# Transformer layer: two gated FFNs around retention and attention heads

A Trainium2 kernel in Tile, and a series of changes to it. Each change is traced through the code, then its result is given.

The kernel keeps activations transposed, as eight [128, 512] tiles, and runs a gated FFN, a mixing stage with four retention heads and eight attention heads, and a second gated FFN. Each fp32 operand of the large matmuls is split into a high and a low F32R part, and `mm3` accumulates three products in PSUM on TensorE. ScalarE does most copies and the table functions, VectorE the low parts and most elementwise work, GpSimd some SBUF-only products, and the sync queue most loads. Nearly all working tiles share tag `s` of pool `sp`, weights pass through the rings `raw`, `wh` and `wl`, and the eight PSUM banks are divided over tags `p`, `s`, `t` and `o`. Order comes from the tracked accesses to each tile and from slot release; `issue_after` additionally keeps `Ln` and `Exp` behind their table load.

## The inputs

The reference program's inputs, by name, type and shape:

~~~text
x: float32 [1, 512, 1024]
ffn1_norm_w: float32 [1, 1024]
ffn1_w_gate: float32 [1, 1024, 2816]
ffn1_w_up: float32 [1, 1024, 2816]
ffn1_w_down: float32 [1, 2816, 1024]
mix_norm_w: float32 [1, 1024]
w_in: float32 [1, 1024, 3584]
ret_out_beta: float32 [1, 512]
q_norm_w: float32 [1, 64]
k_norm_w: float32 [1, 64]
att_out_beta: float32 [1, 512]
w_out: float32 [1, 1024, 1024]
ffn2_norm_w: float32 [1, 1024]
ffn2_w_gate: float32 [1, 1024, 2816]
ffn2_w_up: float32 [1, 1024, 2816]
ffn2_w_down: float32 [1, 2816, 1024]
~~~

## The kernel

This version passes the check below.

~~~python
from contextlib import ExitStack
import concourse.bass as bass
import concourse.tile as tile
from concourse import mybir
from concourse._compat import with_exitstack
F32 = mybir.dt.float32
F32R = mybir.dt.float32r
AF = mybir.ActivationFunctionType
OP = mybir.AluOpType
S = 512
D = 1024
KB = 8
F = 2816
FB = 22
RH, RD = 4, 128
AH, AD = 8, 64
EPS = 1e-6
NT = S // 128
@with_exitstack
def tile_layer(ctx: ExitStack, tc: tile.TileContext, x_t, cols_in, wg1, wu1, wd1, w_int, w_inn,
               w_o, wg2, wu2, wd2, ctab, rtab, atab, out):
    nc = tc.nc
    const = ctx.enter_context(tc.tile_pool(name="const", bufs=1))
    sp = ctx.enter_context(tc.tile_pool(name="sp", bufs=74))
    wp = ctx.enter_context(tc.tile_pool(name="wp", bufs=4))
    cp = ctx.enter_context(tc.tile_pool(name="cp", bufs=16))
    dp = ctx.enter_context(tc.tile_pool(name="dp", bufs=1, space=bass.MemoryType.DRAM))
    pp = ctx.enter_context(tc.tile_pool(name="pp", bufs=1, space=bass.MemoryType.PSUM))
    BANKS = {"p": 2, "s": 2, "t": 3, "o": 1}
    def slot(dt=F32, shape=(128, 512)):
        return sp.tile(list(shape), dt, name="s", tag="s")
    def bank(tag):
        return pp.tile([128, 512], F32, name=tag, tag=tag, bufs=BANKS[tag])
    def col(n):
        return cp.tile([128, n], F32, name="c", tag="c")
    def f32(ap):
        return ap.bitcast(F32)
    cols = const.tile([128, 34], F32, name="cols")
    nc.sync.dma_start(cols, cols_in)
    NW = [cols[:, 8 * i:8 * i + 8] for i in range(3)]
    BETA_R, BETA_A = cols[:, 24:28], cols[:, 28:32]
    QW, KW = cols[:, 32:33], cols[:, 33:34]
    ct = const.tile([128, 6, 128], F32, name="ct")
    IDENT, MASKT, ROT, HEADM, EVENM, ODDM = (ct[:, i, :] for i in range(6))
    ones_d = const.tile([128, 128], F32, name="ones_d")
    nc.vector.memset(ones_d, 1.0 / D)
    ones_r = const.tile([128, 128], F32, name="ones_r")
    nc.vector.memset(ones_r, 1.0 / RD)
    epsc = const.tile([128, 1], F32, name="epsc")
    nc.vector.memset(epsc, EPS)
    zeroc = const.tile([128, 1], F32, name="zeroc")
    nc.vector.memset(zeroc, 0.0)
    def split_w(src, shape):
        n = shape[1] * shape[2]
        raw = wp.tile([128, 1024], F32, name="raw", tag="raw")
        h = wp.tile([128, 1024], F32R, name="wh", tag="wh")
        lo = wp.tile([128, 1024], F32R, name="wl", tag="wl")
        nc.sync.dma_start(raw[:, :n].rearrange("p (a b) -> p a b", a=shape[1]), src)
        nc.scalar.activation(h[:, :n], raw[:, :n], AF.Copy)
        nc.vector.tensor_sub(lo[:, :n], raw[:, :n], f32(h[:, :n]))
        r = lambda t: t[:, :n].rearrange("p (a b) -> p a b", a=shape[1])
        return r(h), r(lo)
    def mm3(ps, wh, wl, xh, xl, start, stop):
        nc.tensor.matmul(ps, wh, xh, start=start, stop=False)
        nc.tensor.matmul(ps, wh, xl, start=False, stop=False)
        nc.tensor.matmul(ps, wl, xh, start=False, stop=stop)
    def split(src, n=512, h=None, lo=None):
        h = slot(F32R) if h is None else h
        lo = slot(F32R) if lo is None else lo
        nc.scalar.activation(h[:, :n], src, AF.Copy)
        nc.vector.tensor_sub(lo[:, :n], src, f32(h[:, :n]))
        return h, lo
    tables = [None]
    def logs_and_exps():
        pre = nc.scalar.preload_act_table_set("natural_log_exp_and_others")
        tc.keep_in_program_order(pre)
        tables[0] = pre.ins
    def ln_exp(*args, **kwargs):
        with tc.issue_after(tables[0]):
            nc.scalar.activation(*args, **kwargs)
    def rsqrt(v):
        y, a = slot(), slot()
        ln_exp(y, v, AF.Ln)
        ln_exp(y, y, AF.Exp, scale=-0.5)
        nc.scalar.activation(a, y, AF.Square)
        nc.vector.scalar_tensor_tensor(a, a, -0.5, v, op0=OP.mult, op1=OP.mult)
        nc.vector.scalar_tensor_tensor(a, a, 1.5, y, op0=OP.add, op1=OP.mult)
        return a
    class Stream:
        def __init__(self, nw):
            self.nw, self.parts, self.ssq = nw, [], None
        def add(self, kb, x):
            w = self.nw[:, kb:kb + 1]
            h, lo = slot(F32R), slot(F32R)
            nc.scalar.activation(h, x, AF.Copy, scale=w)
            nc.vector.scalar_tensor_tensor(lo, x, w, f32(h), op0=OP.mult, op1=OP.subtract)
            self.parts.append((h, lo))
            sq = slot()
            nc.scalar.activation(sq, x, AF.Square)
            if self.ssq is None:
                self.ssq = sq
            else:
                nc.gpsimd.tensor_add(self.ssq, self.ssq, sq)
        def stats(self):
            ps = bank("o")
            nc.tensor.matmul(ps, ones_d, self.ssq, start=True, stop=True)
            v = slot()
            logs_and_exps()
            nc.vector.tensor_scalar(v, ps, EPS, None, op0=OP.add)
            self.v, self.r = v, rsqrt(v)
    def ffn(st, x, wg, wu, wd, nxt):
        hs = []
        for fb in range(FB):
            ps = []
            for w, tag in ((wg, "p"), (wu, "s")):
                wh, wl = split_w(w[fb], (128, 8, 128))
                p = bank(tag)
                for kb in range(KB):
                    xh, xl = st.parts[kb]
                    mm3(p, wh[:, kb], wl[:, kb], xh, xl, kb == 0, kb == KB - 1)
                ps.append(p)
            if fb == 0:
                st.stats()
            g, u = slot(), slot()
            nc.vector.tensor_mul(g, ps[0], st.r)
            nc.scalar.activation(g, g, AF.Silu)
            nc.vector.tensor_mul(u, ps[1], st.r)
            nc.vector.tensor_mul(g, g, u)
            hs.append(split(g))
        for db in range(KB):
            p = bank("ps"[db % 2])
            for f0 in range(0, FB, 8):
                n = min(8, FB - f0)
                wh, wl = split_w(wd[db, :, f0:f0 + n, :], (128, n, 128))
                for j in range(n):
                    fb = f0 + j
                    mm3(p, wh[:, j], wl[:, j], hs[fb][0], hs[fb][1], fb == 0, fb == FB - 1)
            y = slot()
            nc.vector.scalar_tensor_tensor(y, p, 0.5, x[db], op0=OP.mult, op1=OP.add)
            x[db] = y
            nxt(db, y)
    x = []
    s1 = Stream(NW[0])
    for kb in range(KB):
        t = slot()
        nc.sync.dma_start(t, x_t[kb])
        x.append(t)
        s1.add(kb, t)
    nc.sync.dma_start(ct, ctab)
    s2 = Stream(NW[1])
    ffn(s1, x, wg1, wu1, wd1, s2.add)
    saved = dp.tile([KB, 128, S], F32, name="saved")
    for kb in range(KB):
        nc.gpsimd.dma_start(saved[kb], x[kb])
    s2.stats()
    V, R = s2.v, s2.r
    pt = bank("o")
    for t in range(NT):
        nc.tensor.transpose(pt[:, t * 128:(t + 1) * 128], R[:, t * 128:(t + 1) * 128], IDENT)
    rc, rc2 = col(4), col(4)
    nc.vector.tensor_copy(rc, pt[:, ::128])
    nc.vector.tensor_mul(rc2, rc, rc)
    def proj(c):
        wh, wl = split_w(w_int[c], (128, 8, 128))
        p = bank("p")
        for kb in range(KB):
            xh, xl = s2.parts[kb]
            mm3(p, wh[:, kb], wl[:, kb], xh, xl, kb == 0, kb == KB - 1)
        return p
    gates = []
    for h in range(RH):
        p = proj(8 + h)
        g = slot()
        nc.vector.tensor_mul(g, p, R)
        nc.scalar.activation(g, g, AF.Silu)
        gates.append(g)
    logs_and_exps()
    def natural(c0):
        ps = [bank("t") for _ in range(3)] + [bank("o")]
        for c in range(4):
            wh, wl = split_w(w_inn[c0 + c], (128, 2, 512))
            for a in range(2):
                kb = 2 * c + a
                xh, xl = s2.parts[kb]
                for t in range(NT):
                    ts = slice(t * 128, (t + 1) * 128)
                    nc.tensor.matmul(ps[t], xh[:, ts], wh[:, a], start=kb == 0, stop=False)
                    nc.tensor.matmul(ps[t], xh[:, ts], wl[:, a], start=False, stop=False)
                    nc.tensor.matmul(ps[t], xl[:, ts], wh[:, a], start=False, stop=kb == KB - 1)
        return ps
    rv, va = [], []
    def ret_v():
        for t, p in enumerate(natural(4)):
            h, lo = slot(F32R), slot(F32R)
            nc.scalar.activation(h, p, AF.Copy, scale=rc2[:, t:t + 1])
            nc.vector.scalar_tensor_tensor(lo, p, rc2[:, t:t + 1], f32(h), op0=OP.mult, op1=OP.subtract)
            rv.append((h, lo))
    def att_v():
        for t, p in enumerate(natural(0)):
            va.append([])
            for half in range(2):
                h, lo = slot(F32R, (128, 2, 192)), slot(F32R, (128, 2, 192))
                nc.gpsimd.memset(f32(h[:, :, 64:128]), 0.0)
                nc.gpsimd.memset(f32(lo[:, :, 64:128]), 0.0)
                src = p[:, half * 256:half * 256 + 256].rearrange("p (a e d) -> p a e d", a=2, e=2)
                for e in range(2):
                    ho, l_o = h[:, :, 128 * e:128 * e + 64], lo[:, :, 128 * e:128 * e + 64]
                    nc.scalar.activation(ho, src[:, :, e, :], AF.Copy, scale=rc[:, t:t + 1])
                    nc.vector.scalar_tensor_tensor(l_o, src[:, :, e, :], rc[:, t:t + 1], f32(ho),
                                                   op0=OP.mult, op1=OP.subtract)
                va[t].append((h, lo))
    mix = [None] * 8
    def ret_qk(h):
        res = []
        for i in range(2):
            p = proj(4 * i + h)
            cs, sn = slot(), slot()
            nc.sync.dma_start(cs, rtab[h, i, 0])
            nc.sync.dma_start(sn, rtab[h, i, 1])
            sw = slot()
            nc.scalar.activation(sw[0:64], p[64:128], AF.Copy)
            nc.scalar.activation(sw[64:128], p[0:64], AF.Copy)
            nc.gpsimd.tensor_mul(sw, sw, sn)
            nc.vector.tensor_mul(cs, p, cs)
            nc.gpsimd.tensor_add(cs, cs, sw)
            res.append(split(cs))
        return res
    def ret_attend(h, qk):
        (qh, ql), (kh, kl) = qk
        sb = [bank("t") for _ in range(3)]
        place = [(0, 0), (1, 0), (2, 0), (1, 384)]
        ah = [slot(F32R) for _ in range(3)]
        al = [slot(F32R) for _ in range(3)]
        for j in range(NT):
            b, c = place[j]
            n = S - 128 * j
            js = slice(128 * j, 128 * j + 128)
            mm3(sb[b][:, c:c + n], kh[:, js], kl[:, js], qh[:, 128 * j:], ql[:, 128 * j:], True, True)
            ad = sp.tile([128, 128], F32, name="ad", tag="ad", bufs=2)
            nc.vector.tensor_mul(ad, sb[b][:, c:c + 128], MASKT)
            nc.vector.tensor_copy(ah[b][:, c:c + 128], ad)
            nc.vector.tensor_sub(al[b][:, c:c + 128], ad, f32(ah[b][:, c:c + 128]))
            if n > 128:
                o = slice(c + 128, c + n)
                nc.scalar.activation(ah[b][:, o], sb[b][:, o], AF.Copy)
                nc.vector.tensor_sub(al[b][:, o], sb[b][:, o], f32(ah[b][:, o]))
        po = bank("o")
        hs = slice(128 * h, 128 * h + 128)
        for j in range(NT):
            b, c = place[j]
            n = S - 128 * j
            vh, vl = rv[j]
            mm3(po[:, 128 * j:], vh[:, hs], vl[:, hs], ah[b][:, c:c + n], al[b][:, c:c + n],
                j == 0, j == NT - 1)
        sq = slot()
        nc.scalar.activation(sq, po, AF.Square)
        pm = bank("s")
        nc.tensor.matmul(pm, ones_r, sq, start=True, stop=True)
        m = slot()
        nc.vector.scalar_tensor_tensor(m, V, EPS, pm, op0=OP.mult, op1=OP.add)
        r = rsqrt(m)
        nc.gpsimd.tensor_mul(r, r, gates[h])
        o = slot()
        nc.vector.scalar_tensor_tensor(o, po, BETA_R[:, h:h + 1], r, op0=OP.mult, op1=OP.mult)
        mix[h] = split(o)
    acs, asn, mask = slot(), slot(), slot()
    nc.sync.dma_start(acs, atab[0])
    nc.sync.dma_start(asn, atab[1])
    nc.sync.dma_start(mask, atab[2])
    def att_qk(pr):
        res = []
        for i, w in ((0, QW), (1, KW)):
            p = proj(12 + 4 * i + pr)
            sq = slot()
            nc.scalar.activation(sq, p, AF.Square)
            pm = bank("s")
            nc.tensor.matmul(pm, HEADM, sq, start=True, stop=True)
            m = slot()
            nc.vector.scalar_tensor_tensor(m, V, EPS, pm, op0=OP.mult, op1=OP.add)
            r = rsqrt(m)
            q = slot()
            nc.vector.scalar_tensor_tensor(q, p, w, r, op0=OP.mult, op1=OP.mult)
            pr_ = bank("s")
            nc.tensor.matmul(pr_, ROT, q, start=True, stop=True)
            t = slot()
            nc.vector.tensor_mul(t, pr_, asn)
            nc.gpsimd.tensor_mul(q, q, acs)
            nc.gpsimd.tensor_add(q, q, t)
            res.append(split(q))
        return res
    def att_attend(pr, qk):
        (qh, ql), (kh, kl) = qk
        sums = col(8)
        po = bank("o")
        for half in range(2):
            nb = half + 1
            for e in range(2):
                ds = slice(64 * e, 64 * e + 64)
                pts = [bank("t") for _ in range(nb)]
                for ii in range(2):
                    i = 2 * half + ii
                    n = 128 * (i + 1)
                    ps = bank("s")
                    qs = slice(128 * i, 128 * i + 128)
                    mm3(ps[:, :n], qh[ds, qs], ql[ds, qs], kh[ds, :n], kl[ds, :n], True, True)
                    sm = slot()
                    mx, nm = col(1), col(1)
                    nc.vector.tensor_tensor_reduce(out=sm[:, :n], in0=ps[:, :n], in1=mask[:, S - n:],
                                                   scale=1.0, scalar=-1e30, op0=OP.add, op1=OP.max,
                                                   accum_out=mx)
                    nc.vector.tensor_scalar(nm, mx, -0.125, None, op0=OP.mult)
                    ln_exp(sm[:, :n], sm[:, :n], AF.Exp, scale=0.125, bias=nm,
                           accum_out=sums[:, 2 * i + e:2 * i + e + 1])
                    for j in range(i + 1):
                        b, c = divmod(j, 2)
                        o = 256 * c + 128 * (ii if j < 2 * half + 1 else 0)
                        nc.tensor.transpose(pts[b][:, o:o + 128], sm[:, 128 * j:128 * j + 128], IDENT)
                parts = []
                for b in range(nb):
                    n = 384 if b == nb - 1 else 512
                    h, lo = slot(F32R), slot(F32R)
                    nc.scalar.activation(h[:, :n], pts[b][:, :n], AF.Copy)
                    nc.vector.tensor_sub(lo[:, :n], pts[b][:, :n], f32(h[:, :n]))
                    parts.append((h, lo))
                vs = slice(64 * e, 64 * e + 128)
                for j in range(2 * nb):
                    b, c = divmod(j, 2)
                    n = 256 if j < 2 * half + 1 else 128
                    vh, vl = va[j][pr // 2]
                    h, lo = parts[b]
                    mm3(po[:, 256 * nb - n:256 * nb], vh[:, pr % 2, vs], vl[:, pr % 2, vs],
                        h[:, 256 * c:256 * c + n], lo[:, 256 * c:256 * c + n],
                        e == 0 and j == 0, e == 1 and j == 2 * nb - 1)
        sq = slot()
        nc.scalar.activation(sq, po, AF.Square)
        pm = bank("s")
        nc.tensor.matmul(pm, HEADM, sq, start=True, stop=True)
        pl = bank("s")
        m = slot()
        nc.vector.tensor_copy(m.rearrange("p (a d) -> p a d", d=64),
                              sums.unsqueeze(2).to_broadcast([128, 8, 64]))
        for i in range(NT):
            qs = slice(128 * i, 128 * i + 128)
            nc.tensor.transpose(pl[:, qs], m[:, qs], IDENT)
        m = slot()
        nc.scalar.activation(m, pl, AF.Square)
        nc.vector.scalar_tensor_tensor(m, m, EPS, pm, op0=OP.mult, op1=OP.add)
        r = rsqrt(m)
        o = slot()
        nc.vector.scalar_tensor_tensor(o, po, BETA_A[:, pr:pr + 1], r, op0=OP.mult, op1=OP.mult)
        mix[4 + pr] = split(o)
    qa = att_qk(0)
    att_v()
    qr = ret_qk(0)
    for u in range(4):
        att_attend(u, qa)
        if u == 0:
            ret_v()
        if u < 3:
            qa = att_qk(u + 1)
        ret_attend(u, qr)
        if u < 3:
            qr = ret_qk(u + 1)
    s3 = Stream(NW[2])
    order = [4, 0, 5, 1, 6, 2, 7, 3]
    for db in range(KB):
        t = slot()
        nc.gpsimd.dma_start(t, saved[db])
        wh, wl = split_w(w_o[db], (128, 8, 128))
        p = bank("p")
        for n, kb in enumerate(order):
            mm3(p, wh[:, kb], wl[:, kb], mix[kb][0], mix[kb][1], n == 0, n == KB - 1)
        y = slot()
        nc.vector.tensor_add(y, p, t)
        x[db] = y
        s3.add(db, y)
    ffn(s3, x, wg2, wu2, wd2, lambda db, y: nc.sync.dma_start(out[db], y))
def _tables(np):
    f32, f64 = np.float32, np.float64
    def angles(theta, rot):
        half = rot // 2
        inv = f32(theta) ** (-np.arange(half, dtype=f32) * f32(2.0) / f32(rot))
        return np.arange(S, dtype=f32)[None, :] * inv.astype(f32)[:, None]
    ident = np.eye(128, dtype=f32)
    j, i = np.meshgrid(np.arange(128), np.arange(128), indexing="ij")
    maskt = (i >= j).astype(f32)
    rot = np.zeros((128, 128), f32)
    for h in range(2):
        for d in range(8):
            rot[64 * h + 8 + d, 64 * h + d] = 1.0
            rot[64 * h + d, 64 * h + 8 + d] = 1.0
    headm = np.kron(np.eye(2), np.full((64, 64), 1.0 / AD)).astype(f32)
    evenm, oddm = np.zeros((128, 128), f32), np.zeros((128, 128), f32)
    evenm[:64, :64] = 1.0 / AD
    evenm[64, :64] = EPS
    oddm[64:, 64:] = 1.0 / AD
    oddm[0, 64:] = EPS
    ctab = np.stack([ident, maskt, rot, headm, evenm, oddm], axis=1)
    a = angles(10000.0, RD).astype(f64)
    cos, sin = np.concatenate([np.cos(a)] * 2), np.concatenate([-np.sin(a), np.sin(a)])
    t = np.arange(S, dtype=f64)
    rtab = np.zeros((RH, 2, 2, 128, S), f32)
    for h in range(RH):
        lg = np.log(1.0 - 2.0 ** (-5.0 - h))
        for n, g in enumerate((np.exp(lg * t), np.exp(-lg * t) * RD ** -0.5)):
            rtab[h, n, 0] = cos * g
            rtab[h, n, 1] = sin * g
    a = angles(500000.0, 16).astype(f64)
    acos, asin = np.ones((128, S), f64), np.zeros((128, S), f64)
    for h in range(2):
        acos[64 * h:64 * h + 16] = np.concatenate([np.cos(a)] * 2)
        asin[64 * h:64 * h + 16] = np.concatenate([-np.sin(a), np.sin(a)])
    mask = np.zeros((128, S), f32)
    mask[:, 384:] = np.where(j >= i, 0.0, -1e30)
    atab = np.stack([acos.astype(f32), asin.astype(f32), mask])
    return ctab, rtab, atab
def kernel(**inputs):
    import numpy as np
    import concourse.bacc as _bacc
    import concourse.tile as _tile
    from concourse import mybir as _mybir
    from concourse.bass_utils import run_bass_kernel_spmd as _run
    a = {k: np.asarray(v) for k, v in inputs.items()}
    c = np.ascontiguousarray
    def by_out(w):
        k, n = w.shape
        return c(w.reshape(k // 128, 128, n // 128, 128).transpose(2, 1, 0, 3))
    def columns(v):
        return v.reshape(-1, 128).T
    w_in = a["w_in"][0]
    tcols = np.concatenate([w_in[:, 0:512], w_in[:, 512:1024], w_in[:, 1536:2048],
                            w_in[:, 2048:2560], w_in[:, 2560:3072]], axis=1)
    def by_in(w):
        return w.reshape(4, 2, 128, 512).transpose(0, 2, 1, 3)
    ctab, rtab, atab = _tables(np)
    q_w, k_w = a["q_norm_w"][0], a["k_norm_w"][0]
    arrays = {
        "x_t": c(a["x"][0].T).reshape(KB, 128, S),
        "cols": c(np.concatenate([columns(a["ffn1_norm_w"][0]), columns(a["mix_norm_w"][0]),
                                  columns(a["ffn2_norm_w"][0]), columns(a["ret_out_beta"][0]),
                                  columns(a["att_out_beta"][0]),
                                  columns(np.concatenate([q_w, q_w])),
                                  columns(np.concatenate([k_w, k_w]))], axis=1)),
        "wg1": by_out(a["ffn1_w_gate"][0]), "wu1": by_out(a["ffn1_w_up"][0]),
        "wd1": by_out(a["ffn1_w_down"][0]),
        "w_int": by_out(tcols),
        "w_inn": c(np.concatenate([by_in(w_in[:, 3072:3584]), by_in(w_in[:, 1024:1536])])),
        "w_o": by_out(a["w_out"][0]),
        "wg2": by_out(a["ffn2_w_gate"][0]), "wu2": by_out(a["ffn2_w_up"][0]),
        "wd2": by_out(a["ffn2_w_down"][0]),
        "ctab": c(ctab), "rtab": rtab, "atab": atab,
    }
    nc = _bacc.Bacc("TRN2", target_bir_lowering=False, num_devices=1)
    args = [nc.dram_tensor(f"in_{n}_dram", v.shape, _mybir.dt.from_np(v.dtype), kind="ExternalInput").ap()
            for n, v in arrays.items()]
    args.append(nc.dram_tensor("out_0_dram", (KB, 128, S), _mybir.dt.float32, kind="ExternalOutput").ap())
    with _tile.TileContext(nc) as tc:
        tile_layer(tc, *args)
    r = _run(nc, [{f"in_{n}_dram": v for n, v in arrays.items()}], core_ids=[0])
    got = r.results[0]["out_0_dram"]
    return c(got.reshape(D, S).T).reshape(1, S, D)
~~~

## The check

Each version is built for the chip and then run in the instruction-level simulator with its race detector on. The run must end, and the outputs must be finite and agree with the reference within bounds. A version can fail by a data race (a PSUM bank conflict among them), a semaphore race, a deadlock, NaN or inf, wrong values, a read of memory that it has not written, or a refusal by the build. The simulator fills memory that was never written with NaN and refuses most reads of bytes that still belong to an earlier tile. Tile gives a tile its slot at its first write; tiles of one tag take their slots in the order in which the code first writes them, while other ready work may be reordered; a deadlock over slots is found when the kernel is built.

## Change 1, to the kernel above

~~~diff
--- before.py
+++ after.py
@@ -21,7 +21,8 @@
                w_o, wg2, wu2, wd2, ctab, rtab, atab, out):
     nc = tc.nc
     const = ctx.enter_context(tc.tile_pool(name="const", bufs=1))
-    sp = ctx.enter_context(tc.tile_pool(name="sp", bufs=74))
+    NS, NRAW, NSPLIT = 80, 3, 3
+    sp = ctx.enter_context(tc.tile_pool(name="sp", bufs=NS))
     wp = ctx.enter_context(tc.tile_pool(name="wp", bufs=4))
     cp = ctx.enter_context(tc.tile_pool(name="cp", bufs=16))
     dp = ctx.enter_context(tc.tile_pool(name="dp", bufs=1, space=bass.MemoryType.DRAM))
@@ -52,9 +53,9 @@
     nc.vector.memset(zeroc, 0.0)
     def split_w(src, shape):
         n = shape[1] * shape[2]
-        raw = wp.tile([128, 1024], F32, name="raw", tag="raw")
-        h = wp.tile([128, 1024], F32R, name="wh", tag="wh")
-        lo = wp.tile([128, 1024], F32R, name="wl", tag="wl")
+        raw = wp.tile([128, 1024], F32, name="raw", tag="raw", bufs=NRAW)
+        h = wp.tile([128, 1024], F32R, name="wh", tag="wh", bufs=NSPLIT)
+        lo = wp.tile([128, 1024], F32R, name="wl", tag="wl", bufs=NSPLIT)
         nc.sync.dma_start(raw[:, :n].rearrange("p (a b) -> p a b", a=shape[1]), src)
         nc.scalar.activation(h[:, :n], raw[:, :n], AF.Copy)
         nc.vector.tensor_sub(lo[:, :n], raw[:, :n], f32(h[:, :n]))
@@ -252,16 +253,15 @@
             vh, vl = rv[j]
             mm3(po[:, 128 * j:], vh[:, hs], vl[:, hs], ah[b][:, c:c + n], al[b][:, c:c + n],
                 j == 0, j == NT - 1)
-        sq = slot()
+        sq, o = slot(), slot()
         nc.scalar.activation(sq, po, AF.Square)
+        nc.scalar.activation(o, po, AF.Copy, scale=BETA_R[:, h:h + 1])
         pm = bank("s")
         nc.tensor.matmul(pm, ones_r, sq, start=True, stop=True)
-        m = slot()
-        nc.vector.scalar_tensor_tensor(m, V, EPS, pm, op0=OP.mult, op1=OP.add)
-        r = rsqrt(m)
-        nc.gpsimd.tensor_mul(r, r, gates[h])
-        o = slot()
-        nc.vector.scalar_tensor_tensor(o, po, BETA_R[:, h:h + 1], r, op0=OP.mult, op1=OP.mult)
+        nc.gpsimd.tensor_mul(o, o, gates[h])
+        nc.vector.scalar_tensor_tensor(sq, V, EPS, pm, op0=OP.mult, op1=OP.add)
+        r = rsqrt(sq)
+        nc.vector.tensor_mul(o, o, r)
         mix[h] = split(o)
     acs, asn, mask = slot(), slot(), slot()
     nc.sync.dma_start(acs, atab[0])
@@ -271,21 +271,20 @@
         res = []
         for i, w in ((0, QW), (1, KW)):
             p = proj(12 + 4 * i + pr)
-            sq = slot()
+            sq, q = slot(), slot()
             nc.scalar.activation(sq, p, AF.Square)
+            nc.scalar.activation(q, p, AF.Copy, scale=w)
             pm = bank("s")
             nc.tensor.matmul(pm, HEADM, sq, start=True, stop=True)
-            m = slot()
-            nc.vector.scalar_tensor_tensor(m, V, EPS, pm, op0=OP.mult, op1=OP.add)
-            r = rsqrt(m)
-            q = slot()
-            nc.vector.scalar_tensor_tensor(q, p, w, r, op0=OP.mult, op1=OP.mult)
-            pr_ = bank("s")
-            nc.tensor.matmul(pr_, ROT, q, start=True, stop=True)
+            pq = bank("s")
+            nc.tensor.matmul(pq, ROT, q, start=True, stop=True)
+            nc.vector.scalar_tensor_tensor(sq, V, EPS, pm, op0=OP.mult, op1=OP.add)
+            r = rsqrt(sq)
             t = slot()
-            nc.vector.tensor_mul(t, pr_, asn)
+            nc.vector.tensor_mul(t, pq, asn)
             nc.gpsimd.tensor_mul(q, q, acs)
             nc.gpsimd.tensor_add(q, q, t)
+            nc.vector.tensor_mul(q, q, r)
             res.append(split(q))
         return res
     def att_attend(pr, qk):
@@ -331,8 +330,9 @@
                     mm3(po[:, 256 * nb - n:256 * nb], vh[:, pr % 2, vs], vl[:, pr % 2, vs],
                         h[:, 256 * c:256 * c + n], lo[:, 256 * c:256 * c + n],
                         e == 0 and j == 0, e == 1 and j == 2 * nb - 1)
-        sq = slot()
+        sq, o = slot(), slot()
         nc.scalar.activation(sq, po, AF.Square)
+        nc.scalar.activation(o, po, AF.Copy, scale=BETA_A[:, pr:pr + 1])
         pm = bank("s")
         nc.tensor.matmul(pm, HEADM, sq, start=True, stop=True)
         pl = bank("s")
@@ -346,8 +346,7 @@
         nc.scalar.activation(m, pl, AF.Square)
         nc.vector.scalar_tensor_tensor(m, m, EPS, pm, op0=OP.mult, op1=OP.add)
         r = rsqrt(m)
-        o = slot()
-        nc.vector.scalar_tensor_tensor(o, po, BETA_A[:, pr:pr + 1], r, op0=OP.mult, op1=OP.mult)
+        nc.vector.tensor_mul(o, o, r)
         mix[4 + pr] = split(o)
     qa = att_qk(0)
     att_v()
@@ -454,7 +453,7 @@
     args = [nc.dram_tensor(f"in_{n}_dram", v.shape, _mybir.dt.from_np(v.dtype), kind="ExternalInput").ap()
             for n, v in arrays.items()]
     args.append(nc.dram_tensor("out_0_dram", (KB, 128, S), _mybir.dt.float32, kind="ExternalOutput").ap())
-    with _tile.TileContext(nc) as tc:
+    with _tile.TileContext(nc, schedule_with_timeline_sim=True) as tc:
         tile_layer(tc, *args)
     r = _run(nc, [{f"in_{n}_dram": v for n, v in arrays.items()}], core_ids=[0])
     got = r.results[0]["out_0_dram"]
~~~

The change sets `sp` to 80 slots and the `raw`, `wh` and `wl` rings to three, copies `po` and `p` out scaled before the norm, applies `r` last, and turns on `schedule_with_timeline_sim`. Two things are to be checked: whether every first write of tag `s` can get one of the `NS` slots, and whether multiplying by `r` after the `ROT` matmul gives the same `q`.

In code order `ffn` is fullest at `fb` 20: 8 tiles of `x`, 16 of `st.parts`, `st.r`, 40 of `hs`, and `g` with its split pair, which is 68; the down loop reaches 68 again at `db` 6. The attention loop peaks in `ret_attend(u, qr)` at `u` 0: `s2.parts` 16, `V` 1, gates 4, `acs`, `asn` and `mask` 3, `va` 16, `rv` 8, `mix` 2, `qa` 4, `qr` 4, `ah` and `al` 6, which is 64. First writes of a tag follow code order, so the earliest unissued instruction never waits behind a later tile, and 80 slots serve it. Tag `s` and the rings take 160 + 36 KiB, where 148 + 48 stood, and in code order each ring needs one tile at a time. `pm` and `pq` together need two banks of PSUM tag `s`, which has two.

`HEADM` averages the 64 rows of one head, and `V` is equal on all partitions, so `r` is constant over a head in each column. `ROT` mixes no rows of different heads: it exchanges rows `64 * h + d` and `64 * h + 8 + d` for `d` below 8 and gives zero in the other rows. It therefore commutes with `r`, as do the products with `acs` and `asn`, and `q` is the same up to rounding.

Verdict: it passes the check.

Result: the version passed the check.

## Change 2, on top of change 1

This one passes the check and is taken as given; a later change starts from it.

~~~diff
--- before.py
+++ after.py
@@ -28,8 +28,10 @@
     dp = ctx.enter_context(tc.tile_pool(name="dp", bufs=1, space=bass.MemoryType.DRAM))
     pp = ctx.enter_context(tc.tile_pool(name="pp", bufs=1, space=bass.MemoryType.PSUM))
     BANKS = {"p": 2, "s": 2, "t": 3, "o": 1}
+    TAGS = {"s": NS, "qa": 13, "qr": 12}
+    cur = ["s"]
     def slot(dt=F32, shape=(128, 512)):
-        return sp.tile(list(shape), dt, name="s", tag="s")
+        return sp.tile(list(shape), dt, name=cur[0], tag=cur[0], bufs=TAGS[cur[0]])
     def bank(tag):
         return pp.tile([128, 512], F32, name=tag, tag=tag, bufs=BANKS[tag])
     def col(n):
~~~

## Change 3, on top of change 2

~~~diff
--- before.py
+++ after.py
@@ -21,7 +21,7 @@
                w_o, wg2, wu2, wd2, ctab, rtab, atab, out):
     nc = tc.nc
     const = ctx.enter_context(tc.tile_pool(name="const", bufs=1))
-    NS, NRAW, NSPLIT = 80, 3, 3
+    NS, NRAW, NSPLIT = 62, 2, 2
     sp = ctx.enter_context(tc.tile_pool(name="sp", bufs=NS))
     wp = ctx.enter_context(tc.tile_pool(name="wp", bufs=4))
     cp = ctx.enter_context(tc.tile_pool(name="cp", bufs=16))
@@ -227,6 +227,7 @@
             nc.vector.tensor_mul(cs, p, cs)
             nc.gpsimd.tensor_add(cs, cs, sw)
             res.append(split(cs))
+        cur[0] = "s"
         return res
     def ret_attend(h, qk):
         (qh, ql), (kh, kl) = qk
@@ -271,6 +272,7 @@
     nc.sync.dma_start(mask, atab[2])
     def att_qk(pr):
         res = []
+        cur[0] = "qa"
         for i, w in ((0, QW), (1, KW)):
             p = proj(12 + 4 * i + pr)
             sq, q = slot(), slot()
@@ -288,6 +290,7 @@
             nc.gpsimd.tensor_add(q, q, t)
             nc.vector.tensor_mul(q, q, r)
             res.append(split(q))
+        cur[0] = "s"
         return res
     def att_attend(pr, qk):
         (qh, ql), (kh, kl) = qk
@@ -455,7 +458,7 @@
     args = [nc.dram_tensor(f"in_{n}_dram", v.shape, _mybir.dt.from_np(v.dtype), kind="ExternalInput").ap()
             for n, v in arrays.items()]
     args.append(nc.dram_tensor("out_0_dram", (KB, 128, S), _mybir.dt.float32, kind="ExternalOutput").ap())
-    with _tile.TileContext(nc, schedule_with_timeline_sim=True) as tc:
+    with _tile.TileContext(nc) as tc:
         tile_layer(tc, *args)
     r = _run(nc, [{f"in_{n}_dram": v for n, v in arrays.items()}], core_ids=[0])
     got = r.results[0]["out_0_dram"]
~~~

The change lowers `NS` to 62 and `NRAW` and `NSPLIT` to 2, makes `att_qk` allocate under tag `qa`, resets `cur[0]` to `s` after `att_qk` and `ret_qk`, and drops `schedule_with_timeline_sim`. Two things are to be checked: whether the 13 `qa` slots cover the tiles of successive `att_qk` calls, and whether 62 `s` slots cover the tiles live together in `ffn`.

One `att_qk` call allocates 14 tiles under `qa`, but `sq`, `q` and the `y`, `a` of `rsqrt` live beside one finished split pair: 6 together. The four results are last read in `att_attend(u, qa)`, which the code places before `att_qk(u + 1)`. Thirteen `qa` slots hold.

The first `ffn` allocates under `s`. At `fb` 18 the live tiles are `x` 8, `st.parts` 16, `st.r` 1, `hs` 36 and `g` 1: all 62 slots. `nc.vector.tensor_mul(u, ps[1], st.r)` then needs a 63rd.

Nothing can free one. `g` waits for `u`; `x` and `hs` are last read in the down loop, which needs the `hs` of `fb` 18 to 21; `st.r` serves every later `g` and `u`. `st.parts` is read through `fb` 21, but the two PSUM `s` banks hold the unread up products of 18 and 19, so the up matmuls of 20 cannot start. The two `p` banks hold the gates of 19 and 20, whose `g` tiles come after `u`, so the gate matmuls of 21 cannot start either. Both `wh` slots hold weights for those stalled matmuls. The circle is closed.

Verdict: it deadlocks.

Result: the version deadlocked.

~~~text
DeadlockException: Deadlock detected!
Tile s_1526 (needed by I-1529, InstTensorTensor from kernel.py::130) is waiting for a slot of tag 's' (without tag= or offset=, a tile's tag is its name) of pool 'sp' (bufs=62); all of that tag's slots are held by s_100, s_102, s_1027, s_1028, s_103, s_109, s_1099, s_1100, s_111, s_112, s_1171, s_1172, s_118, s_120, s_121, s_1243, s_1244, s_127, s_129, s_130, s_1315, s_1316, s_136, s_138, s_1387, s_1388, s_139, s_145, s_1459, s_1460, s_147, s_148, s_1525, s_223, s_235, s_236, s_307, s_308, s_379, s_380, s_451, s_452, s_523, s_524, s_595, s_596, s_667, s_668, s_739, s_740, s_811, s_812, s_83, s [cut]
[cut]
~~~

## Change 4, on top of change 1

~~~diff
--- before.py
+++ after.py
@@ -453,7 +453,7 @@
     args = [nc.dram_tensor(f"in_{n}_dram", v.shape, _mybir.dt.from_np(v.dtype), kind="ExternalInput").ap()
             for n, v in arrays.items()]
     args.append(nc.dram_tensor("out_0_dram", (KB, 128, S), _mybir.dt.float32, kind="ExternalOutput").ap())
-    with _tile.TileContext(nc, schedule_with_timeline_sim=True) as tc:
+    with _tile.TileContext(nc) as tc:
         tile_layer(tc, *args)
     r = _run(nc, [{f"in_{n}_dram": v for n, v in arrays.items()}], core_ids=[0])
     got = r.results[0]["out_0_dram"]
~~~

The change removes `schedule_with_timeline_sim=True` from the `TileContext` call, so the same kernel is ordered by the default scheduler. Two things are to be checked: whether each `ln_exp` activation still runs with the table set that `logs_and_exps` loads, and whether under the default order every first write of tag `s` can get one of the 80 slots.

`logs_and_exps` loads `natural_log_exp_and_others`, and `tc.keep_in_program_order(pre)` keeps that load at its place. `ln_exp` issues every `Ln` and `Exp` under `with tc.issue_after(tables[0]):`, an edge that either scheduler must respect. In `ffn` each `Silu` acts on a `g` already multiplied by `st.r`, so data puts it after that `rsqrt`; the gate `Silu` calls need `R` in the same way. The Trainium skill's page "ScalarE: Activation LUTs" states that this set has both functions and that the compiler back end puts a load before every activation needing one. The table set is right in any order.

For tag `s`, the code-order maximum is 68: in `ffn` at `fb` 20, `x` 8, `st.parts` 16, `st.r` 1, `hs` 40 and `g` with its split pair 3. `ret_attend(u, qr)` at `u` 0 reaches 64. First writes keep code order within the tag under both schedulers. The earliest unissued instruction thus finds only earlier tiles in the slots, and those without a remaining reader are released. It meets at most 67 others among 80, so it always gets a slot of `s`. The other tags hold by the same argument: in code order no PSUM tag needs more than its banks, and each weight ring needs one tile at a time.

Verdict: it passes the check.

Result: the version passed the check.

## Change 5, to the kernel above

~~~diff
--- before.py
+++ after.py
@@ -21,7 +21,8 @@
                w_o, wg2, wu2, wd2, ctab, rtab, atab, out):
     nc = tc.nc
     const = ctx.enter_context(tc.tile_pool(name="const", bufs=1))
-    sp = ctx.enter_context(tc.tile_pool(name="sp", bufs=74))
+    NS, NRAW, NSPLIT = 62, 2, 2
+    sp = ctx.enter_context(tc.tile_pool(name="sp", bufs=NS))
     wp = ctx.enter_context(tc.tile_pool(name="wp", bufs=4))
     cp = ctx.enter_context(tc.tile_pool(name="cp", bufs=16))
     dp = ctx.enter_context(tc.tile_pool(name="dp", bufs=1, space=bass.MemoryType.DRAM))
~~~

The change defines `NS`, `NRAW` and `NSPLIT` and lowers the `bufs` of pool `sp` from 74 to 62, while `wp` keeps its `bufs=4`. Two things are to be checked: whether 62 slots hold `x`, `st.parts`, `hs` and the working tiles live together in `ffn`, and whether 62 slots hold `s2.parts`, `va`, `rv`, `gates`, `mix` and the temporaries of the attention loop.

When `ffn` first runs, `x` holds 8 slots, `st.parts` 16 and `st.r` 1, and every finished `fb` adds two tiles to `hs`. At `fb` 17 the peak is 25 + 34 + `g`, `h` and `lo`, exactly 62. At `fb` 18, `hs` has 36 tiles and `g` takes the 62nd slot, so `nc.vector.tensor_mul(u, ps[1], st.r)` finds none.

Each holder waits on that write. `g` is released only after its product with `u`. `x` and `hs` are last read in the down loop, which needs the `hs` of `fb` 18 to 21. `st.r` is read by every later `g` and `u`. `st.parts` is needed through `fb` 21, yet the up matmuls of 20 lack a PSUM `s` bank: both hold up products, of 18 and 19, that only a `u` reads. The gate matmuls of 21 lack a `p` bank too: both hold gate products, of 19 and 20, whose `g` tiles come after `u`. No slot returns.

In the attention loop, `ret_attend(u, qr)` at `u` 0 counts 58 standing tiles plus 6 of `ah` and `al`, 64 in code order, also above 62. Those tiles follow `u` in tag `s`, so the build stops in `ffn` first.

Verdict: it deadlocks.

Result: the version deadlocked.

~~~text
DeadlockException: Deadlock detected!
Tile s_1526 (needed by I-1529, InstTensorTensor from kernel.py::128) is waiting for a slot of tag 's' (without tag= or offset=, a tile's tag is its name) of pool 'sp' (bufs=62); all of that tag's slots are held by s_100, s_102, s_1027, s_1028, s_103, s_109, s_1099, s_1100, s_111, s_112, s_1171, s_1172, s_118, s_120, s_121, s_1243, s_1244, s_127, s_129, s_130, s_1315, s_1316, s_136, s_138, s_1387, s_1388, s_139, s_145, s_1459, s_1460, s_147, s_148, s_1525, s_223, s_235, s_236, s_307, s_308, s_379, s_380, s_451, s_452, s_523, s_524, s_595, s_596, s_667, s_668, s_739, s_740, s_811, s_812, s_83, s [cut]
[cut]
~~~
